# Final layer norm output: shift vector pre-written to the output, scaled blocks added by accumulating DMA, with the tail schedule tightened

A Trainium2 kernel in raw Bass, reviewed for correctness before it was run.

## The reference

~~~python
import math
import jax, jax.numpy as jnp
from jax import lax
import numpy as np
D_MODEL = 1024
BATCH = 1
SEQ = 512
DEPTH = 1
HEAD_DIM = 64
FOX_HEADS = 8
SWA_Q_HEADS = 8
SWA_KV_HEADS = 2
SWA_GROUP = SWA_Q_HEADS // SWA_KV_HEADS
WINDOW = 128
Q_BLOCK = 128
ROPE_THETA = 10000.0
D_FF = -(-8 * D_MODEL // (3 * 256)) * 256
DEEPNORM_ALPHA = (2 * DEPTH) ** 0.25
DEEPNORM_BETA = (8 * DEPTH) ** -0.25
LN_EPS = 1e-5
FOX_W = FOX_HEADS * HEAD_DIM
SWA_QW = SWA_Q_HEADS * HEAD_DIM
SWA_KVW = SWA_KV_HEADS * HEAD_DIM
IN_COLS = 3 * FOX_W + FOX_HEADS + SWA_QW + 2 * SWA_KVW + 2 * D_MODEL
kernel_name = "fox_swa_sink_gated_hybrid_deepnorm"
def layer_norm(x, g, b):
    xf = x.astype(jnp.float32)
    mu = jnp.mean(xf, axis=-1, keepdims=True)
    var = jnp.mean(jnp.square(xf - mu), axis=-1, keepdims=True)
    y = (xf - mu) * lax.rsqrt(var + LN_EPS)
    return (y * g.astype(jnp.float32) + b.astype(jnp.float32)).astype(x.dtype)
def apply_rope(x, pos):
    half = x.shape[-1] // 2
    inv_freq = ROPE_THETA ** (-jnp.arange(0, half, dtype=jnp.float32) / half)
    ang = pos[:, None] * inv_freq[None, :]
    cos = jnp.cos(ang)[None, :, None, :]
    sin = jnp.sin(ang)[None, :, None, :]
    xf = x.astype(jnp.float32)
    x1, x2 = xf[..., :half], xf[..., half:]
    out = jnp.concatenate([x1 * cos - x2 * sin, x2 * cos + x1 * sin], axis=-1)
    return out.astype(x.dtype)
def forgetting_attention(q, k, v, log_f):
    B, S, H, dh = q.shape
    nb = S // Q_BLOCK
    scale = 1.0 / math.sqrt(dh)
    c = jnp.cumsum(log_f, axis=1)
    cT = jnp.transpose(c, (0, 2, 1))
    qb = jnp.transpose(q.reshape(B, nb, Q_BLOCK, H, dh), (1, 0, 2, 3, 4))
    cb = jnp.transpose(c.reshape(B, nb, Q_BLOCK, H), (1, 0, 3, 2))
    kpos = jnp.arange(S)
    def one_block(args):
        qi, ci, i = args
        s = jnp.einsum('bqhd,bkhd->bhqk', qi, k, preferred_element_type=jnp.float32) * scale
        bias = ci[..., :, None] - cT[:, :, None, :]
        qpos = i * Q_BLOCK + jnp.arange(Q_BLOCK)
        mask = kpos[None, :] <= qpos[:, None]
        logits = jnp.where(mask[None, None], s + bias, -jnp.inf)
        p = jax.nn.softmax(logits, axis=-1)
        return jnp.einsum('bhqk,bkhd->bqhd', p.astype(v.dtype), v)
    out = lax.map(one_block, (qb, cb, jnp.arange(nb)))
    return jnp.transpose(out, (1, 0, 2, 3, 4)).reshape(B, S, H, dh)
def sliding_window_sink_attention(q, k, v, sinks):
    B, S, Hq, dh = q.shape
    W = WINDOW
    nb = S // W
    scale = 1.0 / math.sqrt(dh)
    qb = q.reshape(B, nb, W, SWA_KV_HEADS, SWA_GROUP, dh)
    def banded(t):
        tb = t.reshape(B, nb, W, SWA_KV_HEADS, dh)
        prev = jnp.concatenate([jnp.zeros_like(tb[:, :1]), tb[:, :-1]], axis=1)
        return jnp.concatenate([prev, tb], axis=2)
    kk, vv = banded(k), banded(v)
    s = jnp.einsum('bnqhgd,bnkhd->bnhgqk', qb, kk, preferred_element_type=jnp.float32) * scale
    i = jnp.arange(W)[:, None]
    j = jnp.arange(2 * W)[None, :]
    diff = W + i - j
    key_abs = jnp.arange(nb)[:, None, None] * W + j[None] - W
    mask = (diff >= 0)[None] & (diff < WINDOW)[None] & (key_abs >= 0)
    s = jnp.where(mask[None, :, None, None], s, -jnp.inf)
    sink = sinks.astype(jnp.float32).reshape(SWA_KV_HEADS, SWA_GROUP)[None, None, :, :, None, None]
    m = jnp.maximum(jnp.max(s, axis=-1, keepdims=True), sink)
    e = jnp.exp(s - m)
    denom = jnp.sum(e, axis=-1, keepdims=True) + jnp.exp(sink - m)
    p = e / denom
    out = jnp.einsum('bnhgqk,bnkhd->bnqhgd', p.astype(v.dtype), vv)
    return out.reshape(B, S, Hq, dh)
def hybrid_mixer(x, w_in, b_forget, attn_sinks, w_o_fox, w_o_swa, w_out):
    B, S, _ = x.shape
    proj = jnp.einsum('bsd,dc->bsc', x, w_in)
    sizes = [FOX_W, FOX_W, FOX_W, FOX_HEADS, SWA_QW, SWA_KVW, SWA_KVW, D_MODEL, D_MODEL]
    idx = list(np.cumsum(sizes)[:-1])
    q_f, k_f, v_f, f_logit, q_s, k_s, v_s, g_f, g_s = jnp.split(proj, idx, axis=-1)
    log_f = jax.nn.log_sigmoid((f_logit + b_forget).astype(jnp.float32))
    o_f = forgetting_attention(q_f.reshape(B, S, FOX_HEADS, HEAD_DIM),
                               k_f.reshape(B, S, FOX_HEADS, HEAD_DIM),
                               v_f.reshape(B, S, FOX_HEADS, HEAD_DIM), log_f)
    o_f = jnp.einsum('bsc,cd->bsd', o_f.reshape(B, S, FOX_W), w_o_fox)
    pos = jnp.arange(S, dtype=jnp.float32)
    qs = apply_rope(q_s.reshape(B, S, SWA_Q_HEADS, HEAD_DIM), pos)
    ks = apply_rope(k_s.reshape(B, S, SWA_KV_HEADS, HEAD_DIM), pos)
    o_s = sliding_window_sink_attention(qs, ks, v_s.reshape(B, S, SWA_KV_HEADS, HEAD_DIM), attn_sinks)
    o_s = jnp.einsum('bsc,cd->bsd', o_s.reshape(B, S, SWA_QW), w_o_swa)
    merged = jax.nn.sigmoid(g_f) * o_f + jax.nn.sigmoid(g_s) * o_s
    return jnp.einsum('bsd,de->bse', merged, w_out)
def swiglu_ffn(x, w_gate, w_up, w_down):
    h = jax.nn.silu(jnp.einsum('bsd,df->bsf', x, w_gate)) * jnp.einsum('bsd,df->bsf', x, w_up)
    return jnp.einsum('bsf,fd->bsd', h, w_down)
def setup_inputs(seed: int = 0) -> dict:
    key = jax.random.key(seed)
    ks = jax.random.split(key, 16)
    L = DEPTH
    nrm = jax.random.normal
    x = nrm(ks[0], (BATCH, SEQ, D_MODEL), jnp.float32)
    col_scale = jnp.concatenate([
        jnp.ones((2 * FOX_W,), jnp.float32),
        jnp.full((FOX_W,), DEEPNORM_BETA, jnp.float32),
        jnp.ones((FOX_HEADS + SWA_QW + SWA_KVW,), jnp.float32),
        jnp.full((SWA_KVW,), DEEPNORM_BETA, jnp.float32),
        jnp.ones((2 * D_MODEL,), jnp.float32)])
    w_in = nrm(ks[1], (L, D_MODEL, IN_COLS), jnp.float32) * (D_MODEL ** -0.5) * col_scale
    b_forget = 1.0 + 0.1 * nrm(ks[2], (L, FOX_HEADS), jnp.float32)
    attn_sinks = 0.5 * nrm(ks[3], (L, SWA_Q_HEADS), jnp.float32)
    w_o_fox = nrm(ks[4], (L, FOX_W, D_MODEL), jnp.float32) * (FOX_W ** -0.5)
    w_o_swa = nrm(ks[5], (L, SWA_QW, D_MODEL), jnp.float32) * (SWA_QW ** -0.5)
    w_out = nrm(ks[6], (L, D_MODEL, D_MODEL), jnp.float32) * (D_MODEL ** -0.5) * DEEPNORM_BETA
    ln1_g = 1.0 + 0.02 * nrm(ks[7], (L, D_MODEL), jnp.float32)
    ln1_b = 0.02 * nrm(ks[8], (L, D_MODEL), jnp.float32)
    w_gate = nrm(ks[9], (L, D_MODEL, D_FF), jnp.float32) * (D_MODEL ** -0.5)
    w_up = nrm(ks[10], (L, D_MODEL, D_FF), jnp.float32) * (D_MODEL ** -0.5)
    w_down = nrm(ks[11], (L, D_FF, D_MODEL), jnp.float32) * (D_FF ** -0.5) * DEEPNORM_BETA
    ln2_g = 1.0 + 0.02 * nrm(ks[12], (L, D_MODEL), jnp.float32)
    ln2_b = 0.02 * nrm(ks[13], (L, D_MODEL), jnp.float32)
    return {"x": x, "w_in": w_in, "b_forget": b_forget, "attn_sinks": attn_sinks,
            "w_o_fox": w_o_fox, "w_o_swa": w_o_swa, "w_out": w_out,
            "ln1_g": ln1_g, "ln1_b": ln1_b, "w_gate": w_gate, "w_up": w_up,
            "w_down": w_down, "ln2_g": ln2_g, "ln2_b": ln2_b}
def reference(x, w_in, b_forget, attn_sinks, w_o_fox, w_o_swa, w_out,
              ln1_g, ln1_b, w_gate, w_up, w_down, ln2_g, ln2_b):
    h = x
    for l in range(DEPTH):
        mix = hybrid_mixer(h, w_in[l], b_forget[l], attn_sinks[l], w_o_fox[l], w_o_swa[l], w_out[l])
        h = layer_norm(DEEPNORM_ALPHA * h + mix, ln1_g[l], ln1_b[l])
        ff = swiglu_ffn(h, w_gate[l], w_up[l], w_down[l])
        h = layer_norm(DEEPNORM_ALPHA * h + ff, ln2_g[l], ln2_b[l])
    return h
_drawn_inputs = setup_inputs
def setup_inputs(seed=0):
    import zlib
    import numpy as np
    out = dict(_drawn_inputs(seed))
    spreads = {}
    factors = {'b_forget': 64.0,
     'attn_sinks': 31.676,
     'ln1_g': 2.756,
     'ln1_b': 2.87,
     'ln2_g': 8.362,
     'ln2_b': 7.942}
    for name, (base, spread) in spreads.items():
        noise = np.random.default_rng([zlib.crc32(name.encode()), seed]).standard_normal(out[name].shape)
        drawn = base * np.exp(spread * noise) if base else spread * noise
        out[name] = __import__('jax').numpy.asarray(drawn.astype(out[name].dtype))
    for name, factor in factors.items():
        out[name] = (out[name] * factor).astype(out[name].dtype)
    return out
~~~

## The kernel before

This version passed the check below.

Parts that the change does not touch are left out, as marked.

~~~python
from contextlib import ExitStack
import numpy as np
import concourse.bass as bass
from concourse import mybir
ALU = mybir.AluOpType
ACT = mybir.ActivationFunctionType
F32 = mybir.dt.float32
F32R = mybir.dt.float32r
BF16 = mybir.dt.bfloat16
AX_X = mybir.AxisListType.X
P = 128
SEQ = 512
D = 1024
D_FF = 2816
HD = 64
HEADS = 8
FOX_W = HEADS * HD
KV_W = 2 * HD
ALPHA = 2.0 ** 0.25
LN_EPS = 1e-5
SCALE = 1.0 / HD ** 0.5
NEG = -1.0e30
TB = SEQ // P
KC = D // P
FT = D_FF // P
N_QS = (0, 1, 4, 5)
N_VK = (2, 3)
N_QF = 6
N_KF = 10
N_V = 14
N_G = 18
N_WO = 34
N_WOUT = 42
N_FF = 50
FF_PLAIN = 2
N_SEVEN = FT - FF_PLAIN
VK_W = 2 * KV_W + HEADS
FIRST = 4
HALF_AFTER = (0, 3)
RAW = 2
SPL = 4
AHEAD = SPL - 1
LATE = tuple(range(N_FF, N_FF + 2 * FF_PLAIN))
LATE_STEP = N_WOUT + 1
PART = (slice(0, D // 2), slice(D // 2, D))
WOUT_TAIL = 4
PAIRS = FT // 2
PARTS = 6
A11, A21, A12, A22, D5, S6 = range(PARTS)
S7, S3 = A21, D5
W11, W12, W22, W21 = range(4)
T1, T3, T2, T4 = range(4)
BX, BY, BZ = 4, 6, 2
PRODUCTS = ((D5, True, T1, BZ, True), (A11, False, W11, BX, True), (S3, False, W22, BZ, False),
            (S6, True, T2, BX, False), (A12, False, W21, BY, True), (S7, True, T3, BX, False),
            (A22, True, T4, BX, False))
M5, M1, M3, M6, M2, M7, M4 = range(len(PRODUCTS))
ITEMS = len(PRODUCTS) * PAIRS
RING = 12
DN_RAW = 16
DN_TAIL = 4
UNITS = 16
N_CUM = 16
LAST_LN = 2 * TB - 1
RIGHT_BY_POOL = (0, 1, 2, LAST_LN - 1)
WARM_UP = 9
ROPE_BANKS = (7, 0, 6, 5)
VK_BANKS = slice(1, 5)
K_BANK = 7
C_BANK = 0
V_BANKS = (2, 3, 4, 7)
O_BANK = 1
WOUT_BANKS = ((6, 7), (0, 1), (2, 3), (4, 5))
FF_BANKS = ((6, 7), (0, 1))
P1, P5, P6, P2, P7, P3, P4 = range(1, 8)
SEVEN = 7
X_BANK = (2, 4)
YZ_BANK = (3, 5)
HALF = SEQ // 2
V5, V6, V7 = range(3)
RAW_A11, RAW_S1, RAW_S3, RAW_A12, RAW_A22, RAW_BLOCKS = range(6)
W_SLOT = {P1: 0, P5: 1, P6: 2, P7: 3, P2: 4, P3: 5, P4: 6}
SPLITS = ((RAW_A11, 0, 2, P5), (RAW_S1, 2, 1, P6), (RAW_S3, 3, 2, P7), (RAW_A12, 5, 2, P4))
ITEM_SLOT = (7, 0, 1, 2, 4, 3, 5, 6)
EARLY = len(ITEM_SLOT)
# ... lines 86 to 107 left out
def half(g):
    return slice(g * HD, (g + 1) * HD)
def bias_rows(g):
    return slice((1 - g) * HD, (1 - g) * HD + 32)
def zero_rows(g):
    return slice((1 - g) * HD + 32, (1 - g) * HD + HD)
def item_place(e):
    return ITEM_SLOT[e] if e < EARLY else e % RING
def item_ahead(e):
    if e < RING:
        return -1
    return ITEM_SLOT.index(e % RING) if e < RING + EARLY else e - RING
def unit_place(a):
    u = a % 8
    return u // 2, u % 2
def program(nc, xT, x, slabs, vk_slabs, gu, wdn, rope, rope_tok, sel, b_forget, sinks, ln1_g, ln1_b, ln2_g, ln2_b, out):
    ctx = ExitStack()
    with ctx:
# ... lines 126 to 128 left out
        def sem(name):
            return ctx.enter_context(nc.semaphore(name))
# ... lines 131 to 209 left out
        tw = nc.dram_tensor("tw", (PAIRS, 4, P, 512), F32, kind="Internal").ap()
        ps = ctx.enter_context(nc.psum_tensor("ps", [P, 8, 512], F32))
# ... lines 212 to 274 left out
        merge_taken = sem("merge_taken")
        merge_sum = sem("merge_sum")
        merge_hi = sem("merge_hi")
        merge_lo = sem("merge_lo")
        block_done = sem("block_done")
        ln_part = sem("ln_part")
        ln_var = sem("ln_var")
        ln_root = sem("ln_root")
        ln_half = sem("ln_half")
        ln_rec = sem("ln_rec")
        ln_newton = sem("ln_newton")
        ln_rstd = sem("ln_rstd")
        ln_centred_l = sem("ln_centred_l")
        ln_centred = sem("ln_centred")
        ln_scaled = sem("ln_scaled")
        ln_left = sem("ln_left")
        ln_right = sem("ln_right")
        hT_done = sem("hT_done")
        hT_hi = sem("hT_hi")
        hT_ready = sem("hT_ready")
        silu_done = sem("silu_done")
        hT_kept = sem("hT_kept")
        v_sum = sem("v_sum")
        v_hi_made = sem("v_hi_made")
        v_lo_made = sem("v_lo_made")
        column_landed = [sem(f"column_landed{r}") for r in range(2)]
        s1_made = sem("s1_made")
        s3w_made = sem("s3w_made")
        s2_made = sem("s2_made")
        s4_made = sem("s4_made")
        split_hi = sem("split_hi")
# ... lines 306 to 323 left out
        bank_taken = sem("bank_taken")
        out_landed = sem("out_landed")
        def slot(ring, n, width=D):
            start = slot_start(n)
# ... lines 328 to 355 left out
        def _(sp):
            def load(n):
                if n < FIRST:
                    src = vk_slabs[n - N_VK[0]]
                    sp.dma_start(first_raw[:, n, 0:width_of(n)], src).then_inc(first_landed[n], 16)
                else:
                    sp.dma_start(raw[:, (n % RAW) * D:(n % RAW + 1) * D], slabs[n - 2])\
                        .then_inc(slab_landed[n % RAW], 16)
            for c in range(KC):
                sp.dma_start(x_raw[:, c, :], xT[c]).then_inc(x_landed[c], 16)
                if c in HALF_AFTER:
                    q = HALF_AFTER.index(c)
                    for n in range(2):
                        sp.dma_start(first_raw[:, n, PART[q]], slabs[n][:, PART[q]])\
                            .then_inc(part_landed[2 * n + q], 16)
            sp.dma_start(cs[:, :, :], rope).then_inc(cs_landed, 16)
            for n in range(2, FIRST + RAW):
                load(n)
                if n == 2:
                    sp.dma_start(cs_tok[:, :, :, :], rope_tok).then_inc(cs_tok_landed, 16)
            def load_ring(first, end):
                with sp.Fori(0, (end - first) // RAW) as i:
                    for r in range(RAW):
                        n = first + r
                        sp.wait_ge(lo_ready, i * RAW + ready(n) - RAW)
                        sp.dma_start(raw[:, (n % RAW) * D:(n % RAW + 1) * D],
                                     slabs[bass.ds(i * RAW + (n - 2), 1)].rearrange("a p n -> (a p) n"))\
                            .then_inc(slab_landed[n % RAW], 16)
            load_ring(FIRST + RAW, N_FF - len(LATE))
            for k in range(len(LATE)):
                n = N_FF - len(LATE) + k
                sp.wait_ge(lo_ready, ready(n) - RAW)
                load(n)
                if k == 0:
                    sp.wait_ge(slab_done, N_WOUT)
                sp.dma_start(late_raw[:, k, :], slabs[LATE[k] - 2]).then_inc(late_landed[k], 16)
            for k in range(N_SEVEN):
                if k == 0:
                    sp.wait_ge(lo_ready, N_FF)
                elif k == 1:
                    sp.wait_ge(hT_done, TB)
                else:
                    sp.wait_ge(split_lo, 4 * (k - 1))
                sp.dma_start(raw_f[k % 2][:, :, :], gu[k][:, 0:RAW_BLOCKS, :]).then_inc(column_landed[k % 2], 16)
            for e in range(ITEMS):
                p, i = divmod(e, PAIRS)
                _, summed, w, _, _ = PRODUCTS[p]
                if e == 0:
                    sp.wait_ge(t_made, 16 * PAIRS)
                    sp.wait_ge(split_lo, 4 * (N_SEVEN - 1))
                elif e == 4:
                    sp.wait_ge(split_lo, 4 * N_SEVEN)
                elif e == 8:
                    sp.wait_ge(product_done, SEVEN * N_SEVEN)
                elif e == 12:
                    sp.wait_ge(ff_done, FT)
                if e >= DN_RAW:
                    sp.wait_ge(item_ready, e - DN_RAW + 1)
                sp.dma_start(item_raw(e), (tw if summed else wdn)[i, w]).then_inc(item_landed[e % DN_RAW], 16)
            for t in range(TB):
                for q in range(2):
                    sp.wait_ge((ln_left, ln_right)[q], TB + t + 1)
                    cols = slice(512 * q, 512 * q + 512)
                    sp.dma_start(out[t * P:(t + 1) * P, cols], res[:, t, cols]).then_inc(out_landed, 16)
            sp.wait_ge(out_landed, 16 * 2 * TB)
        @block.gpsimd
        def _(pool):
            pool.memset(ident[:, :], 0.0).then_inc(consts_made, 1)
            pool.memset(ones[:, :], 1.0).then_inc(consts_made, 1)
            pool.memset(mask_b[:, :], 0.0).then_inc(consts_made, 1)
            pool.memset(stack[:, :, :], 1.0).then_inc(consts_made, 1)
            pool.wait_ge(consts_made, 4)
            pool.affine_select(out=ident[:, :], in_=ident[:, :], compare_op=ALU.not_equal, fill=1.0,
                               base=0, pattern=[[-1, P]], channel_multiplier=1).then_inc(consts_made, 1)
            pool.affine_select(out=tri[:, :], in_=ones[:, :], compare_op=ALU.is_ge, fill=0.0,
                               base=0, pattern=[[1, P]], channel_multiplier=-1).then_inc(consts_made, 1)
            pool.affine_select(out=mask_b[:, 0:P], in_=mask_b[:, 0:P], compare_op=ALU.is_gt, fill=NEG,
                               base=0, pattern=[[1, P]], channel_multiplier=-1).then_inc(consts_made, 1)
            pool.affine_select(out=mask_b[:, P:2 * P], in_=mask_b[:, P:2 * P], compare_op=ALU.is_ge, fill=NEG,
                               base=0, pattern=[[-1, P]], channel_multiplier=1).then_inc(consts_made, 1)
# ... lines 436 to 451 left out
            def t_sums(i):
                pool.dma_start(flat(tw[i]), flat(wdn[i])).then_inc(t_copied, 16)
                pool.wait_ge(t_copied, 16 * (i + 1))
                pool.dma_start(flat(tw[i, T1:T3 + 1]), flat(wdn[i, W12:W22 + 1]), accum_op=ALU.add,
                               max_dma_last_dim=4096).then_inc(t_first, 16)
                pool.wait_ge(t_first, 16 * (i + 1))
                pool.dma_start(flat(tw[i, T2:T2 + 1]), flat(tw[i, T1:T1 + 1]), accum_op=ALU.add,
                               max_dma_last_dim=4096).then_inc(t_second, 16)
                pool.wait_ge(t_second, 16 * (i + 1))
                pool.dma_start(flat(tw[i, T4:T4 + 1]), flat(tw[i, T2:T2 + 1]), accum_op=ALU.add,
                               max_dma_last_dim=4096).then_inc(t_made, 16)
            T_FIRST = 7
            pool.wait_ge(slab_done, N_QF)
            for i in range(T_FIRST):
                t_sums(i)
            pool.wait_ge(pv_done, UNITS)
            pool.dma_start(res[:, :, :], x.rearrange("(t p) d -> p t d", p=P)).then_inc(res_landed, 16)
            pool.dma_start(ln1p[:, 0, :], ln1_g.partition_broadcast(P)).then_inc(res_landed, 16)
            pool.dma_start(ln1p[:, 1, :], ln1_b.partition_broadcast(P)).then_inc(res_landed, 16)
            def right_half(k):
                r = res[:, k % TB, D // 2:D]
                b = (ln1p, ln2p)[k // TB][:, 1, D // 2:D]
                pool.wait_ge(ln_scaled, RIGHT_BY_POOL.index(k) + 1)
                pool.tensor_tensor(r, r, b, ALU.add).then_inc(ln_right, 1)
            pool.wait_ge(res_landed, 48)
            for i in range(T_FIRST, PAIRS):
                t_sums(i)
            for k in RIGHT_BY_POOL[:-1]:
                right_half(k)
            pool.wait_ge(product_done, SEVEN * N_SEVEN)
            pool.dma_start(ln2p[:, 0, :], ln2_g.partition_broadcast(P)).then_inc(ln2_landed, 16)
            pool.dma_start(ln2p[:, 1, :], ln2_b.partition_broadcast(P)).then_inc(ln2_landed, 16)
            def part(i, k):
                return parts[:, i, k * 2 * P:(k + 1) * 2 * P]
            pool.wait_ge(part_made, 3 * PAIRS)
            for i in range(PAIRS):
                pool.wait_ge(item_ready, M5 * PAIRS + i + 1)
                pool.tensor_tensor(part(i, S3), part(i, S6), part(i, A12), ALU.add).then_inc(s3_made, 1)
            pool.wait_ge(ln2_landed, 32)
            pool.wait_ge(ln_right, RIGHT_BY_POOL[-1])
            right_half(RIGHT_BY_POOL[-1])
        @block.scalar
        def _(act):
            def slab_hi(n):
                if n < FIRST:
                    act.wait_ge(first_landed[n], 16)
                else:
                    act.wait_ge(slab_landed[n % RAW], landed_count(n))
                    act.wait_ge(slab_done, n - SPL + 1)
                act.activation(slot(sh, n, width_of(n)), raw_of(n), ACT.Copy).then_inc(hi_ready, 1)
            def late_slab_hi(k):
                act.wait_ge(late_landed[k], 16)
                act.activation(late_sh[:, k, :], late_raw[:, k, :], ACT.Copy).then_inc(late_hi, 1)
            def rope_rotate(n, k):
                b = proj_bank(n)
                act.wait_ge(slab_done, n + 1)
# ... lines 508 to 512 left out
                for q in range(4):
                    last = act.activation(rope2[32 * (q ^ 1):32 * (q ^ 1) + 32, :], ps[32 * q:32 * q + 32, b, :],
                                          ACT.Copy, scale=SCALE)
                last.then_inc(rope_rot, 1)
            def rope_split(n, k):
                act.wait_ge(rope_sum, k + 1)
                for g in range(2):
                    last = act.activation(q_s[half(g), 2 * k + g, :], rope1[k % 2][half(g), :], ACT.Copy)
                last.then_inc(rope_hi, 1)
            def keys_hi():
                act.wait_ge(kT_done, 1)
                for g in range(2):
                    for dst in range(2):
                        last = act.activation(kh_s[half(dst), g, :], ps[half(g), K_BANK, :], ACT.Copy)
                last.then_inc(kT_hi, 1)
            def take(n):
                b = proj_bank(n)
                if n == N_VK[1]:
                    act.wait_ge(slab_done, n + 1)
                    act.wait_ge(k_part, 2)
                    act.activation(v_s[:, :, :, 0:HD],
                                   ps[:, VK_BANKS, 0:KV_W].rearrange("p t (g d) -> p t g d", g=2),
                                   ACT.Copy).then_inc(vs_hi, 1)
                elif N_QF <= n < N_KF:
                    act.wait_ge(slab_done, n + 1)
                    for g in range(2):
                        last = act.activation(q_f[half(g), 2 * (n - N_QF) + g, :], ps[half(g), b, :], ACT.Copy,
                                              scale=SCALE)
                    last.then_inc(qk_hi, 1)
                elif N_KF <= n < N_V:
                    act.wait_ge(slab_done, n + 1)
                    for g in range(2):
                        for dst in range(2):
                            last = act.activation(kh_f[half(dst), 2 * (n - N_KF) + g, :], ps[half(g), b, :], ACT.Copy)
                    last.then_inc(qk_hi, 1)
                elif n == N_G - 1:
                    act.wait_ge(slab_done, n + 1)
                    for t in range(TB):
                        act.activation(v_f[:, t, :, 0:HD], ps[:, V_BANKS[t], :].rearrange("p (h d) -> p h d", d=HD),
                                       ACT.Copy).then_inc(v_hi, 1)
                elif N_G <= n < N_WO:
                    act.wait_ge(slab_done, n + 1)
                    m, w = (n - N_G) // 2, (n - N_G) % 2
                    act.activation(gates[:, m, w, :], ps[:, b, :], ACT.Copy).then_inc(gate_taken, 1)
            def exps(a):
                b = a % 2
# ... lines 559 to 571 left out
            def augment(a):
# ... lines 573 to 577 left out
                if a >= 10:
                    act.wait_ge(scores_done, a - 1)
                act.activation(q_aug[half(g), g, :], q_f[half(g), a - 8, :].bitcast(F32), ACT.Copy)
                act.activation(k_aug[half(g), g, :], kl_f[half(g), j, :].bitcast(F32), ACT.Copy).then_inc(aug_ready, 1)
            def take_probT(a):
                act.wait_ge(probT_done, a + 1)
                if a >= 1:
                    act.wait_ge(pv_done, a)
                for k, (bank, w) in enumerate(pt_parts(a)):
                    act.activation(pth[:, 512 * k:512 * k + w], ps[:, bank, 0:w], ACT.Copy).then_inc(probT_hi, 1)
            def take_o_low(a):
                j, g = unit_place(a)
                act.wait_ge(pv_done, a + 1)
                if a >= 1:
                    act.wait_ge(o_sum_done, a)
                act.activation(o_low[half(g), :], ps[half(1), O_BANK, :], ACT.Copy).then_inc(o_low_done, 1)
            def take_o(a):
                j, g = unit_place(a)
                act.wait_ge(o_sum_done, a + 1)
                act.activation((o_s if a < 8 else o_f)[half(g), j, 0, :], o_sum[half(g), :], ACT.Copy)\
                    .then_inc(o_hi, 1)
            def rstd_root(k):
                act.wait_ge(ln_var, k + 1)
                if k == 0:
                    act.wait_ge(consts_made, 10)
                act.activation(rstd[:, k % 2, 1:2], mv[:, k % 2, 1:2], ACT.Sqrt, bias=eps_sb[:, :]).then_inc(ln_root, 1)
            def scale_right(k):
                r = res[:, k % TB, D // 2:D]
                act.wait_ge(ln_centred, k + 1)
                act.wait_ge(ln_rstd, k + 1)
                act.activation(r, r, ACT.Copy, scale=rstd[:, k % 2, 3:4]).then_inc(ln_scaled, 1)
            def h_hi(t):
                act.wait_ge(hT_done, t + 1)
                for q in range(2):
                    src = ps[:, WOUT_BANKS[t][q], :].rearrange("p (c k) -> p c k", c=4)
                    act.activation(hTh[:, 4 * q:4 * q + 4, t * P:(t + 1) * P], src, ACT.Copy)\
                        .then_inc(hT_hi, 1)
            def part_of_slab_hi(n, q):
                act.wait_ge(part_landed[2 * n + q], 16)
                act.activation(slot(sh, n)[:, PART[q]], raw_of(n)[:, PART[q]], ACT.Copy)\
                    .then_inc(hi_ready if q else part_hi, 1)
            for c in range(KC):
                act.wait_ge(x_landed[c], 16)
                act.activation(xh[:, c, :], x_raw[:, c, :], ACT.Copy).then_inc(x_hi, 1)
                if c in HALF_AFTER:
                    for n in range(2):
                        part_of_slab_hi(n, HALF_AFTER.index(c))
# ... lines 625 to 630 left out
            for n in range(1, N_WOUT + KC - WOUT_TAIL + 1):
# ... lines 632 to 656 left out
                if n == N_V:
                    act.wait_ge(fg_dve, 3)
                    act.activation(fg[:, 2, :], fg[:, 1, :], ACT.Exp, scale=-1.0).then_inc(fg_act, 1)
                    act.wait_ge(fg_dve, 4)
                    act.activation(fg[:, 4, :], fg[:, 3, :], ACT.Ln).then_inc(fg_act, 1)
# ... lines 662 to 665 left out
                if N_WO < n <= N_WOUT:
                    m = n - 1 - N_WO
                    act.wait_ge(merge_sum, m + 1)
                    act.activation(mh[:, m, :], mg[:, m % 2, :], ACT.Copy).then_inc(merge_hi, 1)
            def keep_h(t, q):
                act.wait_ge(hT_ready, t + 1)
                src = ps[:, WOUT_BANKS[t][q], :].rearrange("p (c k) -> p c k", c=4)
                act.activation(hT_f[:, 4 * q:4 * q + 4, t * P:(t + 1) * P], src, ACT.Copy).then_inc(hT_kept, 1)
            def silu(f):
                if f < FF_PLAIN:
# ... lines 676 to 680 left out
            def v_hi_of(j, src, dst):
                act.wait_ge(v_sum, j)
                act.activation(dst, src, ACT.Copy).then_inc(v_hi_made, 1)
            def column_hi(k, u):
                first, at_slot, blocks, user = SPLITS[u]
# ... lines 686 to 704 left out
            def keep_z(k):
                act.wait_ge(product_done, SEVEN * k + P5)
                if k >= 2:
                    act.wait_ge(up2_made, k - 1)
                act.activation(zt[:, k % 2, :], ps[:, YZ_BANK[k % 2], HALF:SEQ], ACT.Copy).then_inc(z_kept, 1)
            def item_split(e):
                p, i = divmod(e, PAIRS)
# ... lines 712 to 723 left out
                else:
                    act.wait_ge(item_done, max(item_ahead(e), e - RING) + 1)
                act.activation(ah[:, e % RING, :], item_part(e), ACT.Copy)
                act.wait_ge(item_landed[e % DN_RAW], 16 * (e // DN_RAW + 1))
                act.activation(item_slot(sh, e), item_raw(e), ACT.Copy).then_inc(item_hi, 1)
            for k in range(2):
                rstd_root(k)
                scale_right(k)
            h_hi(0)
            rstd_root(2)
            h_hi(1)
            keep_h(0, 0)
            scale_right(2)
            keep_h(0, 1)
            keep_h(1, 0)
# ... lines 739 to 767 left out
                silu(k + FF_PLAIN)
            k = N_SEVEN - 1
            column_hi(k, 3)
            keep_x(k, 0)
            keep_z(k)
            item_split(0)
            keep_x(k, 1)
            for e in range(1, 6):
                item_split(e)
            silu(FT - 1)
            item_split(6)
            item_split(7)
            for e in range(EARLY, ITEMS):
                item_split(e)
                for k in (TB, TB + 1):
                    if e == M7 * PAIRS + RING + 5 * (k - TB):
                        rstd_root(k)
            rstd_root(LAST_LN - 1)
            scale_right(LAST_LN - 1)
            rstd_root(LAST_LN)
        @block.vector
        def _(dve):
            def slab_lo(n):
                dve.wait_ge(hi_ready, ready(n))
                w = width_of(n)
                dve.tensor_tensor(slot(sl, n, w), raw_of(n), slot(sh, n, w).bitcast(F32),
                                  ALU.subtract).then_inc(lo_ready, 1)
            def late_slab_lo(k):
                dve.wait_ge(late_hi, k + 1)
                low(late_sl[:, k, :], late_raw[:, k, :], late_sh[:, k, :]).then_inc(late_lo, 1)
            def low(dst, src, hi):
                return dve.tensor_tensor(dst, src, hi.bitcast(F32), ALU.subtract)
            def rope_cosine(n, k):
                dve.wait_ge(slab_done, n + 1)
# ... lines 802 to 808 left out
            def rope_add(k):
                dve.wait_ge(rope_sin, k + 1)
                dve.wait_ge(rope_cos, k + 1)
                dve.tensor_tensor(rope1[k % 2][:, :], rope1[k % 2][:, :], rope3[:, :], ALU.add).then_inc(rope_sum, 1)
            def rope_low(n, k):
                dve.wait_ge(rope_sum, k + 1)
# ... lines 815 to 819 left out
            def rotate_keys():
# ... lines 821 to 828 left out
                for h in range(2):
                    dve.tensor_tensor(k_rot[:, :, :, h, :], k_rot[:, :, :, h, :], k_sin[:, :, :, h, :],
                                      ALU.add if h else ALU.subtract).then_inc(k_rotated, 1)
            def keys_low():
                dve.wait_ge(kT_hi, 1)
# ... lines 834 to 935 left out
            def normalise(a):
                b = a % 2
                dve.wait_ge(exp_done, a + 1)
                if a < 8:
                    dve.tensor_tensor(den[:, b, :], den[:, b, :], esink[:, b, :], ALU.add).then_inc(den_part, 1)
                    dve.wait_ge(den_part, a + 1)
                dve.reciprocal(rden[:, b, :], den[:, b, :]).then_inc(rden_done, 1)
# ... lines 943 to 952 left out
            def sum_o(a):
                j, g = unit_place(a)
                dve.wait_ge(o_low_done, a + 1)
                if a >= 1:
                    dve.wait_ge(o_lo, a)
                dve.tensor_tensor(o_sum[half(g), :], ps[half(0), O_BANK, :], o_low[half(g), :], ALU.add)\
                    .then_inc(o_sum_done, 1)
            def take_o(a):
# ... lines 961 to 965 left out
            def merge(m):
# ... lines 967 to 975 left out
                if m >= 2:
                    dve.wait_ge(merge_hi, m - 1)
                dve.tensor_tensor(mg[:, m % 2, :], mt1[:, :], mt2[:, :], ALU.add).then_inc(merge_sum, 1)
            def merge_low(m):
                dve.wait_ge(merge_hi, m + 1)
# ... lines 981 to 987 left out
            def columns(q):
                return slice(512 * q, 512 * q + 512)
            def residual(t, q):
                if q == 0 and t == 0:
                    dve.wait_ge(res_landed, 48)
                if q == 0 and t >= 2:
                    dve.wait_ge(ln_right, t - 1)
                if t == TB - 1:
                    dve.wait_ge(slab_done, N_FF)
                else:
                    dve.wait_ge(block_done, 2 * t + q + 1)
                r = res[:, t, columns(q)]
                return signal(dve.scalar_tensor_tensor(out=r, in0=r, scalar=ALPHA, in1=ps[:, WOUT_BANKS[t][q], :],
                                                       op0=ALU.mult, op1=ALU.add))
            def statistics(k, q, after):
                dve.wait_ge(ln_part, after)
                return signal(dve.bn_stats(stats[:, k % 2, 6 * q:6 * q + 6], res[:, k % TB, columns(q)]))
            def variance(k, after):
                dve.wait_ge(ln_part, after)
                dve.bn_aggr(mv[:, k % 2, :], stats[:, k % 2, :]).then_inc(ln_var, 1)
            def root_start(k):
                s = k % 2
                if k >= 2:
                    dve.wait_ge(ln_left, k - 1)
                    dve.wait_ge(ln_right, k - 1)
                dve.wait_ge(ln_var, k + 1)
                dve.tensor_scalar(rstd[:, s, 0:1], mv[:, s, 1:2], LN_EPS, -0.5, ALU.add, ALU.mult).then_inc(ln_half, 1)
            def root_step(k):
                v, root, r, y = (rstd[:, k % 2, q:q + 1] for q in range(4))
                dve.wait_ge(ln_root, k + 1)
                dve.reciprocal(r, root).then_inc(ln_rec, 1)
                dve.wait_ge(ln_rec, k + 1)
                dve.wait_ge(ln_half, k + 1)
                dve.tensor_scalar(y, r, v, r, ALU.mult, ALU.mult).then_inc(ln_newton, 1)
            def root_end(k):
                _, _, r, y = (rstd[:, k % 2, q:q + 1] for q in range(4))
                dve.wait_ge(ln_newton, k + 1)
                dve.tensor_scalar(y, y, 1.5, r, ALU.add, ALU.mult).then_inc(ln_rstd, 1)
            def centre(k, q):
                gamma = (ln1p, ln2p)[k // TB]
                if k == TB:
                    dve.wait_ge(ln2_landed, 32)
                r = res[:, k % TB, columns(q)]
                dve.scalar_tensor_tensor(out=r, in0=r, scalar=mv[:, k % 2, 0:1], in1=gamma[:, 0, columns(q)],
                                         op0=ALU.subtract, op1=ALU.mult).then_inc(ln_centred if q else ln_centred_l, 1)
            def centre_both(k):
                root_start(k)
                centre(k, 0)
                root_step(k)
                centre(k, 1)
                root_end(k)
            def scale(k, q):
                beta = (ln1p, ln2p)[k // TB]
                dve.wait_ge(ln_centred if q else ln_centred_l, k + 1)
                dve.wait_ge(ln_rstd, k + 1)
                if q:
                    dve.wait_ge(ln_right, k)
                r = res[:, k % TB, columns(q)]
                dve.scalar_tensor_tensor(out=r, in0=r, scalar=rstd[:, k % 2, 3:4], in1=beta[:, 1, columns(q)],
                                         op0=ALU.mult, op1=ALU.add).then_inc(ln_right if q else ln_left, 1)
            def scale_both(k):
                scale(k, 0)
                if k not in RIGHT_BY_POOL:
                    scale(k, 1)
            def to_variance(t):
                first, second = residual(t, 0), residual(t, 1)
                statistics(t, 0, first)
                variance(t, statistics(t, 1, second))
            def h_lo(t):
                tok = slice(t * P, (t + 1) * P)
                for q in range(2):
                    dve.wait_ge(hT_hi, 2 * t + q + 1)
# ... lines 1060 to 1163 left out
            def s1_s3(k):
                r = raw_f[k % 2]
                dve.wait_ge(column_landed[k % 2], 16 * (k // 2 + 1))
                dve.tensor_tensor(r[:, RAW_S1, :], r[:, RAW_S1, :], r[:, RAW_S3, :], ALU.add).then_inc(s1_made, 1)
                dve.wait_ge(s1_made, k + 1)
                dve.tensor_tensor(r[:, RAW_S3, :], r[:, RAW_A11, :], r[:, RAW_S3, :], ALU.add).then_inc(s3w_made, 1)
            def s2(k):
                r = raw_f[k % 2]
                dve.wait_ge(split_lo, 4 * k + 1)
                dve.tensor_tensor(r[:, RAW_S1, :], r[:, RAW_S1, :], r[:, RAW_A11, :], ALU.add).then_inc(s2_made, 1)
            def s4(k):
                r = raw_f[k % 2]
                dve.wait_ge(split_lo, 4 * k + 3)
                dve.wait_ge(s2_made, k + 1)
                dve.tensor_tensor(r[:, RAW_A12, :], r[:, RAW_S1, :], r[:, RAW_A12, :], ALU.add).then_inc(s4_made, 1)
            def up_right(k):
                dve.wait_ge(product_done, SEVEN * k + P7)
# ... lines 1181 to 1220 left out
            def into_residual(t, q, bank, sign, before):
                if before:
                    dve.wait_ge(bank_taken, before)
                else:
                    dve.wait_ge((ln_left, ln_right)[q], t + 1)
                r = res[:, t, columns(q)]
                if before:
# ... lines 1228 to 1298 left out
            hidden_sums(PAIRS - 1)
            item_low(6)
            item_low(7)
            for e in range(EARLY, ITEMS):
                item_low(e)
                if e <= M7 * PAIRS + RING - 2 and e % PAIRS == RING - 2 and e > PAIRS:
                    take_product(e // PAIRS - 1)
                if e == M4 * PAIRS + DN_TAIL + 3:
                    dve.wait_ge(block0_done, 1)
                    take_bank(M7, 0)
                    dve.wait_ge(item_done, PAIRS * (M7 + 1))
                    take_bank(M7, 1)
                    for k in (TB + 2, TB + 3):
                        taken_statistics(k, 1, 9 + k - TB)
                for k in (TB, TB + 1):
                    step = e - (M7 * PAIRS + RING - 1) - 5 * (k - TB)
                    if step == 0:
                        taken_statistics(k, 0, 9 + k - TB)
                        variance(k, taken_statistics(k, 1, 7 + k - TB))
                    elif step == 1:
                        root_start(k)
                        centre(k, 0)
                    elif step == 2:
                        root_step(k)
                        centre(k, 1)
                        root_end(k)
                    elif step in (3, 4):
                        scale(k, step - 3)
            k = TB + 2
            dve.wait_ge(block0_done, 2)
            take_bank(M4, 0)
            variance(k, taken_statistics(k, 0, 13))
            centre_both(k)
            scale_both(k)
            k = LAST_LN
            dve.wait_ge(item_done, ITEMS)
            take_bank(M4, 1)
            variance(k, taken_statistics(k, 0, 14))
            centre_both(k)
            scale_both(k)
        @block.tensor
        def _(pe):
            def mm3(dst, lh, ll, rh, rl, start, stop):
                pe.matmul(dst, lh, rh, start=start, stop=False)
                pe.matmul(dst, ll, rh, start=False, stop=False)
                return pe.matmul(dst, lh, rl, start=False, stop=stop)
            def cut(n, a, b):
                if n in LATE:
                    return late_sh[:, n - LATE[0], a:b], late_sl[:, n - LATE[0], a:b]
                s = slot_start(n)
                return sh[:, s + a:s + b], sl[:, s + a:s + b]
            def scores(a):
# ... lines 1351 to 1370 left out
                for i, (bank, col, w, k0, _) in enumerate(regions):
                    pe.matmul(ps[:, bank, col:col + w], q[:, i * P:(i + 1) * P], kh[:, k0 * P:k0 * P + w],
                              start=bank not in seen, stop=False, skip_group_check=True)
                    seen.add(bank)
                for i, (bank, col, w, k0, _) in enumerate(regions):
                    pe.matmul(ps[:, bank, col:col + w], qh[:, i * P:(i + 1) * P], kl[:, k0 * P:k0 * P + w],
                              start=False, stop=False, skip_group_check=True)
                for i, (bank, col, w, _, _) in enumerate(regions):
                    mw = min(w, 2 * P) if a < 8 else P
                    last = pe.matmul(ps[:, bank, col + w - mw:col + w], ident_b[:, :], mask_b[:, 2 * P - mw:2 * P],
                                     start=False, stop=True, skip_group_check=True)
# ... lines 1382 to 1565 left out
            def turn_h(t):
                pe.wait_ge(ln_left, t + 1)
                pe.wait_ge(ln_right, t + 1)
                for c in range(KC):
                    last = pe.transpose(ps[:, WOUT_BANKS[t][c // 4], (c % 4) * P:(c % 4 + 1) * P],
# ... lines 1571 to 1600 left out
            upper, lower = slice(0, KC // 2), slice(KC // 2, KC)
            def product(p, bank, cols, bh, bl, start):
                for c in range(KC // 2):
                    w = slice(W_SLOT[p] * 512 + c * P, W_SLOT[p] * 512 + (c + 1) * P)
# ... lines 1605 to 1722 left out
def kernel(**inputs):
# ... lines 1724 to 1745 left out
    args = [nc.dram_tensor(f"in_{k}", v.shape, mybir.dt.from_np(v.dtype), kind="ExternalInput").ap()
            for k, v in arrays.items()]
    out = nc.dram_tensor("out_0", (SEQ, D), F32, kind="ExternalOutput").ap()
# ... lines 1749 to 1752 left out
~~~

## The change

The shift of the second layer norm leaves the compute engines for the first three token blocks. The Sync queue writes the broadcast `ln2_b` rows into `out` early. The Scalar engine then scales each whole centred block by rstd in place, and a GpSimd accumulating DMA adds it onto the shift rows already in `out`. With those Vector scale steps gone, the statistics of block TB+1 start three items after block TB instead of five; the last block keeps the old scale-and-store path.

~~~diff
--- before.py
+++ after.py
@@ -61,9 +61,10 @@
 DN_TAIL = 4
 UNITS = 16
 N_CUM = 16
 LAST_LN = 2 * TB - 1
-RIGHT_BY_POOL = (0, 1, 2, LAST_LN - 1)
+RIGHT_BY_POOL = (0, 1, 2)
+ADDED = TB - 1
 WARM_UP = 9
 ROPE_BANKS = (7, 0, 6, 5)
 VK_BANKS = slice(1, 5)
 K_BANK = 7
@@ -286,8 +287,11 @@
         ln_rstd = sem("ln_rstd")
         ln_centred_l = sem("ln_centred_l")
         ln_centred = sem("ln_centred")
         ln_scaled = sem("ln_scaled")
+        ln_block = sem("ln_block")
+        beta_out = sem("beta_out")
+        out_added = sem("out_added")
         ln_left = sem("ln_left")
         ln_right = sem("ln_right")
         hT_done = sem("hT_done")
         hT_hi = sem("hT_hi")
@@ -410,15 +414,20 @@
                 elif e == 12:
                     sp.wait_ge(ff_done, FT)
                 if e >= DN_RAW:
                     sp.wait_ge(item_ready, e - DN_RAW + 1)
+                if e == M3 * PAIRS:
+                    sp.wait_ge(ln2_landed, 32)
+                if M3 * PAIRS <= e < M3 * PAIRS + ADDED:
+                    t = e - M3 * PAIRS
+                    sp.dma_start(out[t * P:(t + 1) * P, :], ln2p[:, 1, :]).then_inc(beta_out, 16)
                 sp.dma_start(item_raw(e), (tw if summed else wdn)[i, w]).then_inc(item_landed[e % DN_RAW], 16)
-            for t in range(TB):
-                for q in range(2):
-                    sp.wait_ge((ln_left, ln_right)[q], TB + t + 1)
-                    cols = slice(512 * q, 512 * q + 512)
-                    sp.dma_start(out[t * P:(t + 1) * P, cols], res[:, t, cols]).then_inc(out_landed, 16)
-            sp.wait_ge(out_landed, 16 * 2 * TB)
+            for q in range(2):
+                sp.wait_ge((ln_left, ln_right)[q], TB + 1)
+                cols = slice(512 * q, 512 * q + 512)
+                sp.dma_start(out[ADDED * P:TB * P, cols], res[:, ADDED, cols]).then_inc(out_landed, 16)
+            sp.wait_ge(out_landed, 32)
+            sp.wait_ge(out_added, 16 * ADDED)
         @block.gpsimd
         def _(pool):
             pool.memset(ident[:, :], 0.0).then_inc(consts_made, 1)
             pool.memset(ones[:, :], 1.0).then_inc(consts_made, 1)
@@ -469,15 +478,15 @@
             pool.dma_start(ln1p[:, 0, :], ln1_g.partition_broadcast(P)).then_inc(res_landed, 16)
             pool.dma_start(ln1p[:, 1, :], ln1_b.partition_broadcast(P)).then_inc(res_landed, 16)
             def right_half(k):
                 r = res[:, k % TB, D // 2:D]
-                b = (ln1p, ln2p)[k // TB][:, 1, D // 2:D]
+                b = ln1p[:, 1, D // 2:D]
                 pool.wait_ge(ln_scaled, RIGHT_BY_POOL.index(k) + 1)
                 pool.tensor_tensor(r, r, b, ALU.add).then_inc(ln_right, 1)
             pool.wait_ge(res_landed, 48)
             for i in range(T_FIRST, PAIRS):
                 t_sums(i)
-            for k in RIGHT_BY_POOL[:-1]:
+            for k in RIGHT_BY_POOL:
                 right_half(k)
             pool.wait_ge(product_done, SEVEN * N_SEVEN)
             pool.dma_start(ln2p[:, 0, :], ln2_g.partition_broadcast(P)).then_inc(ln2_landed, 16)
             pool.dma_start(ln2p[:, 1, :], ln2_b.partition_broadcast(P)).then_inc(ln2_landed, 16)
@@ -486,11 +495,12 @@
             pool.wait_ge(part_made, 3 * PAIRS)
             for i in range(PAIRS):
                 pool.wait_ge(item_ready, M5 * PAIRS + i + 1)
                 pool.tensor_tensor(part(i, S3), part(i, S6), part(i, A12), ALU.add).then_inc(s3_made, 1)
-            pool.wait_ge(ln2_landed, 32)
-            pool.wait_ge(ln_right, RIGHT_BY_POOL[-1])
-            right_half(RIGHT_BY_POOL[-1])
+            pool.wait_ge(beta_out, 16 * ADDED)
+            for t in range(ADDED):
+                pool.wait_ge(ln_block, t + 1)
+                pool.dma_start(out[t * P:(t + 1) * P, :], res[:, t, :], accum_op=ALU.add).then_inc(out_added, 16)
         @block.scalar
         def _(act):
             def slab_hi(n):
                 if n < FIRST:
@@ -605,8 +615,14 @@
                 r = res[:, k % TB, D // 2:D]
                 act.wait_ge(ln_centred, k + 1)
                 act.wait_ge(ln_rstd, k + 1)
                 act.activation(r, r, ACT.Copy, scale=rstd[:, k % 2, 3:4]).then_inc(ln_scaled, 1)
+            def scale_block(k):
+                act.wait_ge(ln_centred_l, k + 1)
+                act.wait_ge(ln_centred, k + 1)
+                act.wait_ge(ln_rstd, k + 1)
+                act.activation(res[:, k % TB, :], res[:, k % TB, :], ACT.Copy, scale=rstd[:, k % 2, 3:4])\
+                    .then_inc(ln_block, 1)
             def h_hi(t):
                 act.wait_ge(hT_done, t + 1)
                 for q in range(2):
                     src = ps[:, WOUT_BANKS[t][q], :].rearrange("p (c k) -> p c k", c=4)
@@ -779,12 +795,14 @@
             item_split(7)
             for e in range(EARLY, ITEMS):
                 item_split(e)
                 for k in (TB, TB + 1):
-                    if e == M7 * PAIRS + RING + 5 * (k - TB):
+                    if e == M7 * PAIRS + RING + 3 * (k - TB):
                         rstd_root(k)
+                    elif e == M7 * PAIRS + RING + 3 * (k - TB) + 3:
+                        scale_block(k)
             rstd_root(LAST_LN - 1)
-            scale_right(LAST_LN - 1)
+            scale_block(LAST_LN - 1)
             rstd_root(LAST_LN)
         @block.vector
         def _(dve):
             def slab_lo(n):
@@ -1006,9 +1024,11 @@
                 dve.wait_ge(ln_part, after)
                 dve.bn_aggr(mv[:, k % 2, :], stats[:, k % 2, :]).then_inc(ln_var, 1)
             def root_start(k):
                 s = k % 2
-                if k >= 2:
+                if k >= TB + 2:
+                    dve.wait_ge(ln_block, k - TB - 1)
+                elif k >= 2:
                     dve.wait_ge(ln_left, k - 1)
                     dve.wait_ge(ln_right, k - 1)
                 dve.wait_ge(ln_var, k + 1)
                 dve.tensor_scalar(rstd[:, s, 0:1], mv[:, s, 1:2], LN_EPS, -0.5, ALU.add, ALU.mult).then_inc(ln_half, 1)
@@ -1040,9 +1060,9 @@
                 beta = (ln1p, ln2p)[k // TB]
                 dve.wait_ge(ln_centred if q else ln_centred_l, k + 1)
                 dve.wait_ge(ln_rstd, k + 1)
                 if q:
-                    dve.wait_ge(ln_right, k)
+                    dve.wait_ge(ln_right, min(k, TB))
                 r = res[:, k % TB, columns(q)]
                 dve.scalar_tensor_tensor(out=r, in0=r, scalar=rstd[:, k % 2, 3:4], in1=beta[:, 1, columns(q)],
                                          op0=ALU.mult, op1=ALU.add).then_inc(ln_right if q else ln_left, 1)
             def scale_both(k):
@@ -1310,9 +1330,9 @@
                     take_bank(M7, 1)
                     for k in (TB + 2, TB + 3):
                         taken_statistics(k, 1, 9 + k - TB)
                 for k in (TB, TB + 1):
-                    step = e - (M7 * PAIRS + RING - 1) - 5 * (k - TB)
+                    step = e - (M7 * PAIRS + RING - 1) - 3 * (k - TB)
                     if step == 0:
                         taken_statistics(k, 0, 9 + k - TB)
                         variance(k, taken_statistics(k, 1, 7 + k - TB))
                     elif step == 1:
@@ -1321,16 +1341,13 @@
                     elif step == 2:
                         root_step(k)
                         centre(k, 1)
                         root_end(k)
-                    elif step in (3, 4):
-                        scale(k, step - 3)
             k = TB + 2
             dve.wait_ge(block0_done, 2)
             take_bank(M4, 0)
             variance(k, taken_statistics(k, 0, 13))
             centre_both(k)
-            scale_both(k)
             k = LAST_LN
             dve.wait_ge(item_done, ITEMS)
             take_bank(M4, 1)
             variance(k, taken_statistics(k, 0, 14))
~~~

## The check

The check is the build for the chip, then a run in the instruction-level simulator with its race detector on. The run must end, and the outputs must be finite and agree with the reference within bounds. The ways it can end:

A. it passes
B. a data race: two accesses to the same memory (SBUF, PSUM or DRAM) that nothing orders, a PSUM bank conflict among them
C. a semaphore race: a wait that different increments can meet, or an increment or clear that is not ordered with a wait and can change what the wait sees
D. deadlock or hang: instructions wait on each other for ever, whether the build finds the cycle, the simulator stops, or the run times out
E. NaN or inf turns up in an output or on the way
F. wrong values: finite, but they differ from the reference by more than the check allows
G. a read of memory that was never written or still holds another tile's data, or an access out of bounds
H. the build refuses the kernel: no space, an operand or instruction that the hardware rules do not allow, or a check of the builder such as low-precision accumulation
I. the chip stops the program with an error

## The review, before the run

Constants used: TB=4, PAIRS=11, RING=12, ITEMS=77, ADDED=3, M3\*PAIRS=22, M7\*PAIRS=55.

**`out` in DRAM.** This is the largest new hazard. SP writes shift rows for blocks 0 to 2 at e=22, 23 and 24, after `sp.wait_ge(ln2_landed, 32)`, which is the full count of the two parameter loads. Each DMA adds 16 to `beta_out`. Pool runs `pool.wait_ge(beta_out, 16 * ADDED)` = 48 before its first accumulate into `out`, so all three writes have landed. The Trainium skill's page "DMA: Bandwidth & Descriptors" warns that an accumulate reads its destination and writes it later with nothing holding the bytes. Here the three accumulates cover distinct rows, and the plain stores of block 3 cover rows 384 to 511. No two overlap.

**Accumulate source.** Pool waits `ln_block >= t+1`. `scale_block(4)`, `(5)` and `(6)` give 1, 2 and 3 in ACT program order, matching t=0, 1 and 2. Each waits for both centre halves and for `ln_rstd`, so the whole row it rewrites is ready.

**Accumulate form.** It is issued from gpsimd, as accumulation requires. Unlike `t_sums` it omits `max_dma_last_dim`. Its SBUF side is [128, 1024], so runs are 4 KiB, within the 2048-element CCE limit. `res` is already stored to F32 `out` by SP, so no cast is involved. `ln2p` must also be F32 for the new SP store, and its allocation is not shown.

**`ln_left` / `ln_right`.** `ln_left` gets 4 from the first norm and 1 from `scale(7,0)`. `ln_right` gets 3 from Pool, 1 from `scale(3,1)` and 1 from `scale(7,1)`. SP waits `TB + 1` = 5 on each. `dve.wait_ge(ln_right, min(k, TB))` gives 3 for k=3 and 4 for k=7, both reachable and ordered. `ln_scaled` reaches 3 and Pool now waits for at most 3.

**`rstd` slots.** `root_start(6)` waits `ln_block` 1 and `root_start(7)` waits 2. Those are exactly the ACT readers of slots 0 and 1. `root_start(4)` and `(5)` keep the old waits of 3 and 4, both met by the first norm.

**`mv` and `stats` slots.** `variance(6)` overwrites slot 0, read by `centre(4)` and `rstd_root(4)`. ACT waited `ln_centred` 5 at e=70, and DVE later waits for item 71's high half, so the order holds even without relying on in-order DVE completion. `variance(7)` is covered the same way through `scale_block(5)` at e=73 and item 74. `stats` slot 1 is read by `variance(5)` at e=69, before `taken_statistics(7, 1, ...)` rewrites it at e=73.

**Earlier schedule.** DVE steps for k=4 run at e=66, 67 and 68, and for k=5 at 69, 70 and 71. The guard `e <= M7 * PAIRS + RING - 2` is 65, so five products of two banks are taken by then and `bank_taken` is 10. The next take is at e=73. The statistics of k=5 therefore see the same residual at 69 as they did at 71.

**ACT/DVE cycle.** ACT runs `rstd_root(4)` after item 67 and needs variance from DVE iteration 66. At e=70 it runs `scale_block(4)`, which needs iteration 68, then `rstd_root(5)`, which needs iteration 69. At e=73 `scale_block(5)` needs iteration 71. Every dependence points to an earlier iteration, and all of these values of e are below 77. After the loop, `rstd_root(6)`, `scale_block(6)` and `rstd_root(7)` match the DVE order.

**Pool/SP cycle.** Pool reaches its `beta_out` wait after its `s3_made` sums. SP at e=24 needs only `item_ready` 9 and `ln2_landed`, which Pool issued earlier. There is no cycle.

**End of run.** SP waits `out_landed` 32 for two stores and `out_added` 48 for three. Each shared DMA semaphore is waited on only at its full total.

**Numerics.** (x − mu)·gamma·rstd in fp32 added to beta differs from the fused form only in rounding. `out` is written before the accumulate reads it, so no unwritten memory enters.

**Least trust.** The accumulating DMA from SBUF into the external output without the size argument, because the builder's rule for it is not visible. Three more semaphores are also needed; the full count is hidden.

Chances: A 0.87, B 0.04, C 0.01, D 0.02, E 0.01, F 0.02, G 0.01, H 0.02, I 0.00.

Forecast: A

## The result

The version passed the check.

## An earlier try

An earlier version of this change failed with a semaphore race:

~~~text
SemaphoreRace: SP (I-382) increments semaphore 246:out_landed from 48 to 64 and is not ordered after Pool (I-7105)'s wait for it >= 48, which can be met by Pool (I-539) (incremented it to 16), Pool (I-541) (incremented it to 32), Pool (I-543) (incremented it to 48) and also by Pool (I-541) (incremented it to 32), Pool (I-543) (incremented it to 48) and this update: on hardware the wait may pass after either.
~~~

From that version to this one:

~~~diff
--- before.py
+++ after.py
@@ -284,18 +284,19 @@
         ln_half = sem("ln_half")
         ln_rec = sem("ln_rec")
         ln_newton = sem("ln_newton")
         ln_rstd = sem("ln_rstd")
         ln_centred_l = sem("ln_centred_l")
         ln_centred = sem("ln_centred")
         ln_scaled = sem("ln_scaled")
         ln_block = sem("ln_block")
         beta_out = sem("beta_out")
+        out_added = sem("out_added")
         ln_left = sem("ln_left")
         ln_right = sem("ln_right")
         hT_done = sem("hT_done")
         hT_hi = sem("hT_hi")
         hT_ready = sem("hT_ready")
         silu_done = sem("silu_done")
         hT_kept = sem("hT_kept")
         v_sum = sem("v_sum")
         v_hi_made = sem("v_hi_made")
@@ -418,19 +419,20 @@
                     sp.wait_ge(ln2_landed, 32)
                 if M3 * PAIRS <= e < M3 * PAIRS + ADDED:
                     t = e - M3 * PAIRS
                     sp.dma_start(out[t * P:(t + 1) * P, :], ln2p[:, 1, :]).then_inc(beta_out, 16)
                 sp.dma_start(item_raw(e), (tw if summed else wdn)[i, w]).then_inc(item_landed[e % DN_RAW], 16)
             for q in range(2):
                 sp.wait_ge((ln_left, ln_right)[q], TB + 1)
                 cols = slice(512 * q, 512 * q + 512)
                 sp.dma_start(out[ADDED * P:TB * P, cols], res[:, ADDED, cols]).then_inc(out_landed, 16)
-            sp.wait_ge(out_landed, 16 * (ADDED + 2))
+            sp.wait_ge(out_landed, 32)
+            sp.wait_ge(out_added, 16 * ADDED)
         @block.gpsimd
         def _(pool):
             pool.memset(ident[:, :], 0.0).then_inc(consts_made, 1)
             pool.memset(ones[:, :], 1.0).then_inc(consts_made, 1)
             pool.memset(mask_b[:, :], 0.0).then_inc(consts_made, 1)
             pool.memset(stack[:, :, :], 1.0).then_inc(consts_made, 1)
             pool.wait_ge(consts_made, 4)
             pool.affine_select(out=ident[:, :], in_=ident[:, :], compare_op=ALU.not_equal, fill=1.0,
                                base=0, pattern=[[-1, P]], channel_multiplier=1).then_inc(consts_made, 1)
@@ -491,19 +493,19 @@
             def part(i, k):
                 return parts[:, i, k * 2 * P:(k + 1) * 2 * P]
             pool.wait_ge(part_made, 3 * PAIRS)
             for i in range(PAIRS):
                 pool.wait_ge(item_ready, M5 * PAIRS + i + 1)
                 pool.tensor_tensor(part(i, S3), part(i, S6), part(i, A12), ALU.add).then_inc(s3_made, 1)
             pool.wait_ge(beta_out, 16 * ADDED)
             for t in range(ADDED):
                 pool.wait_ge(ln_block, t + 1)
-                pool.dma_start(out[t * P:(t + 1) * P, :], res[:, t, :], accum_op=ALU.add).then_inc(out_landed, 16)
+                pool.dma_start(out[t * P:(t + 1) * P, :], res[:, t, :], accum_op=ALU.add).then_inc(out_added, 16)
         @block.scalar
         def _(act):
             def slab_hi(n):
                 if n < FIRST:
                     act.wait_ge(first_landed[n], 16)
                 else:
                     act.wait_ge(slab_landed[n % RAW], landed_count(n))
                     act.wait_ge(slab_done, n - SPL + 1)
                 act.activation(slot(sh, n, width_of(n)), raw_of(n), ACT.Copy).then_inc(hi_ready, 1)
~~~

## Which parts matter

Each of these was run through the same check:

- the change without its part at lines 414 to 473 (from `sp.dma_start(item_raw(e), (tw if summed else wdn)[i, w]).then_inc(item`) of the kernel before: deadlocked ("DeadlockException: Deadlock detected! / simulate(): machine quiescent with 5 timeline(s) still parked — deadlock: /   core 0 I-382: parked on SemWait { wait: SyncWait { sync_type: semaphore, id: 196, ant_name: Some("ln_left"), wait_mode: sem_ge_imm, wait_value: Some(6), wait_reg: None }, receive_overhead_ns: 0 }")
- the change without its part at lines 479 to 492 (from `for k in RIGHT_BY_POOL[:-1]:`) of the kernel before: deadlocked ("DeadlockException: Deadlock detected! / simulate(): machine quiescent with 37 timeline(s) still parked — deadlock: /   core 0 I-1197: parked on SemWait { wait: SyncWait { sync_type: semaphore, id: 198, ant_name: Some("hT_done"), wait_mode: sem_ge_imm, wait_value: Some(3), wait_reg: None }, receive_overhead_ns: 8 }")
- the change without its part at lines 609 to 786 (from `def h_hi(t):`) of the kernel before: deadlocked ("DeadlockException: Deadlock detected! / simulate(): machine quiescent with 5 timeline(s) still parked — deadlock: /   core 0 I-1981: parked on SemWait { wait: SyncWait { sync_type: semaphore, id: 191, ant_name: Some("ln_centred"), wait_mode: sem_ge_imm, wait_value: Some(7), wait_reg: None }, receive_overhead_ns: 4 }")

## Why

**The shift rows come before the accumulates.** SP writes `ln2p[:, 1, :]` into rows of `out` at e = 22, 23 and 24, and each write adds 16 to `beta_out`. Pool waits `pool.wait_ge(beta_out, 16 * ADDED)`, which is 48, before its first `accum_op=ALU.add` into `out`. All three writes have therefore landed, and only they raise that semaphore. This wait orders the accumulate's read of `out` after SP's write.

**The source rows come before the accumulates.** Pool waits `ln_block >= t + 1`. ACT runs `scale_block` for k = 4, 5 and 6 in that order, and each waits for `ln_centred_l`, `ln_centred` and `ln_rstd`. No printed line rewrites `res` blocks 0 to 2 afterwards.

**The completion semaphores are split.** This is the place that failed in the earlier try. There the Pool accumulates and the SP stores both raised `out_landed`, and SP waited for the full 80. The detector still reported a Pool wait (I-7105) for 48. Pool's own three increments could meet it, and so could two of them plus SP's store I-382. Now SP's two stores raise `out_landed` to 32 and Pool's three accumulates raise `out_added` to 48, so no SP store can stand in for an accumulate. No printed Pool line waits on `out_landed`, so the origin of I-7105 is not shown.

**The counts match the shortened tail.** `ln_left` ends at 5: four from the first norm and one from `scale(7, 0)`. `ln_right` also ends at 5. The run with the old SP loop shows what a mismatch does. Its t = 1 trip waits for `ln_left` >= 6, and SP I-382 parked on exactly that value. In that run Pool's `beta_out` wait also has no increment behind it.

**Pool's first-norm halves.** `RIGHT_BY_POOL` is now `(0, 1, 2)`, so the loop must cover the whole tuple. With the old Pool lines, `[:-1]` stops after block 1. `right_half(2)` then comes after `pool.wait_ge(product_done, SEVEN * N_SEVEN)` in Pool's order. `turn_h(2)` on PE needs `ln_right` 3, which only that call supplies. The run parked on `hT_done` >= 3, which fits. That PE's products come after `turn_h(2)` is inferred, since PE's call order is left out.

**Reuse of the `rstd` slots.** `root_start(6)` and `root_start(7)` wait for `ln_block` 1 and 2, which are signalled by the ACT reads of slots 0 and 1. With the ACT part left out nothing raises `ln_block`, so DVE stops at `root_start(6)`. In DVE order `centre(6, 1)` comes after that wait. ACT's old `scale_right(6)` needs `ln_centred` 7 from it, and the run parked on that value. Keeping the old guard would have made `root_start(6)` wait for `ln_left` 5, whose last increment is `scale(7, 0)`, later on the same engine (not run).

**The last scale.** `scale(7, 1)` waits `min(k, TB)`, which is 4. The old `k` would ask for 7 (not run).

**The tighter schedule.** DVE handles k = 4 at e = 66 to 68 and k = 5 at e = 69 to 71. ACT takes the roots at 67 and 70 and the block scales at 70 and 73. Each wait on DVE in these calls points to an earlier DVE iteration.

**What stays unsettled.** Each left-out run removes nearly all of one engine's part, so it shows that the parts depend on each other and does not show that any one guard is needed. No run isolates the spacing of three, and no run shows a gain in time.

## On a chip

The skill page "DMA: Bandwidth & Descriptors" says an accumulating DMA reads its destination and writes it later with nothing holding the bytes in between, so on a chip the result rests, among other things, on the full `beta_out` count and on the three accumulates covering distinct rows, both of which the code provides. Nothing shown gives a chip run or timings, so whether the accumulating tail is faster there is open.

## The review in hindsight

The forecast was right. What decided it was counting totals against waits: 48 on `beta_out` before any accumulate, 5 on `ln_left` and `ln_right`, 3 and 4 for `min(k, TB)`, and `ln_block` 1 and 2 for the `rstd` slots. Two of the left-out runs parked on waits these counts explain: `ln_left` 6 in one, and `ln_centred` 7, held up behind `ln_block` 1, in another.

One step was weaker than it looked: "Each shared DMA semaphore is waited on only at its full total." The earlier try would have passed that test too, because its one printed wait on `out_landed` was the full 80, yet it failed over a Pool wait for 48. What removes that race in this version is that SP's stores and Pool's accumulates no longer raise the same semaphore, and the review did not give that reason.

The place it trusted least, the accumulate without `max_dma_last_dim`, built and ran without complaint.

## What to carry to other kernels

When DMAs move to another engine, give each issuing engine its own completion semaphore, and still check its partial waits, since several DMAs in flight from one engine can fill a partial count in different ways. Waiting for the full total at one place is not enough if another wait on the same semaphore asks for a partial count that different increments can reach. When a producer of a shared counter is removed, recount every remaining wait on it across all engines: the run with the old SP loop parked on an `ln_left` count that was no longer reached. Before a DMA accumulates into memory, wait for the full count of the DMAs that wrote it, as the skill's DMA page requires.
